# A change to a kernel

A Trainium2 kernel in Tile. Each change is traced through the code before it is run; then its result is given, and at the end why.

## The inputs

From the reference program:

~~~python
D_MODEL = 1024
BATCH = 1
SEQ = 256
DEPTH = 1
SB_HEADS = 8
SB_HEAD_DIM = 64
SB_WIDTH = SB_HEADS * SB_HEAD_DIM
DIFF_HEADS = 4
DIFF_HEAD_DIM = 64
DIFF_V_DIM = 2 * DIFF_HEAD_DIM
DIFF_QK_WIDTH = DIFF_HEADS * 2 * DIFF_HEAD_DIM
DIFF_V_WIDTH = DIFF_HEADS * DIFF_V_DIM
N_BRANCHES = 2
IN_WIDTH = 3 * SB_WIDTH + 2 * DIFF_QK_WIDTH + DIFF_V_WIDTH + N_BRANCHES * D_MODEL
Q_BLOCK = 128
N_EXPERTS = 32
TOP_K = 4
D_EXPERT = D_MODEL
SWIGLU_LIMIT = 7.0
SWIGLU_ALPHA = 1.702
RMS_EPS = 1e-6
N_MOD = 6
kernel_name = 'hybrid_sb_diffattn_moe_block'
_drawn_inputs = setup_inputs
def setup_inputs(seed: int = 0) -> dict:
    key = jax.random.key(seed)
    ks = jax.random.split(key, 24)
    D = D_MODEL
    L = DEPTH
    def nrm(k, shape, std):
        return jax.random.normal(k, shape, jnp.float32) * std
    return {
        'x': nrm(ks[0], (BATCH, SEQ, D), 1.0),
        'c': nrm(ks[1], (BATCH, D), 1.0),
        'w_mod': nrm(ks[2], (L, D, N_MOD * D), 0.5 * D ** -0.5),
        'b_mod': nrm(ks[3], (L, N_MOD * D), 0.01),
        'g_pre_mix': 1.0 + nrm(ks[4], (L, D), 0.05),
        'g_post_mix': 1.0 + nrm(ks[5], (L, D), 0.05),
        'w_in': nrm(ks[6], (L, D, IN_WIDTH), D ** -0.5),
        'lambda_q1': nrm(ks[7], (L, DIFF_HEAD_DIM), 0.1),
        'lambda_k1': nrm(ks[8], (L, DIFF_HEAD_DIM), 0.1),
        'lambda_q2': nrm(ks[9], (L, DIFF_HEAD_DIM), 0.1),
        'lambda_k2': nrm(ks[10], (L, DIFF_HEAD_DIM), 0.1),
        'g_subln': 1.0 + nrm(ks[11], (L, DIFF_V_DIM), 0.05),
        'w_branch_sb': nrm(ks[12], (L, SB_WIDTH, D), SB_WIDTH ** -0.5),
        'w_branch_diff': nrm(ks[13], (L, DIFF_V_WIDTH, D), DIFF_V_WIDTH ** -0.5),
        'w_out': nrm(ks[14], (L, D, D), D ** -0.5),
        'g_pre_ffn': 1.0 + nrm(ks[15], (L, D), 0.05),
        'g_post_ffn': 1.0 + nrm(ks[16], (L, D), 0.05),
        'w_router': nrm(ks[17], (L, D, N_EXPERTS), D ** -0.5),
        'b_router': nrm(ks[18], (L, N_EXPERTS), 0.01),
        'w_gate_up': nrm(ks[19], (L, N_EXPERTS, D, 2 * D_EXPERT), D ** -0.5),
        'b_gate_up': nrm(ks[20], (L, N_EXPERTS, 2 * D_EXPERT), 0.01),
        'w_down': nrm(ks[21], (L, N_EXPERTS, D_EXPERT, D), D_EXPERT ** -0.5),
        'b_down': nrm(ks[22], (L, N_EXPERTS, D), 0.01),
    }
def setup_inputs(seed=0):
    import zlib
    import numpy as np
    out = dict(_drawn_inputs(seed))
    spreads = {}
    factors = {'lambda_k1': 200.0,
     'lambda_q2': 8.0,
     'lambda_k2': 8.0,
     'g_post_ffn': 4.062,
     'b_router': 2.814,
     'b_gate_up': 8.0,
     'b_down': 8.0,
     'lambda_q1': 64.0}
    for name, (base, spread) in spreads.items():
        noise = np.random.default_rng([zlib.crc32(name.encode()), seed]).standard_normal(out[name].shape)
        drawn = base * np.exp(spread * noise) if base else spread * noise
        out[name] = __import__('jax').numpy.asarray(drawn.astype(out[name].dtype))
    for name, factor in factors.items():
        out[name] = (out[name] * factor).astype(out[name].dtype)
    return out
~~~

## The kernel

This version passes the check below. Parts that the changes do not touch are left out, as marked.

~~~python
from contextlib import ExitStack
import concourse.bass as bass
import concourse.tile as tile
from concourse import mybir
from concourse._compat import with_exitstack
FT = mybir.dt.float32
FR = mybir.dt.float32r
I32 = mybir.dt.int32
U32 = mybir.dt.uint32
AF = mybir.ActivationFunctionType
OP = mybir.AluOpType
AX = mybir.AxisListType
PSUM = bass.MemoryType.PSUM
D = 1024
S = 256
NK = D // 128
E = 32
TOPK = 4
EPS = 1e-6
LAM_INIT = 0.2
N_SPLIT = 2
EXP_LN = "natural_log_exp_and_others"
N_LATE = 6
CHUNKS = ((64, 32), (96, 32), (128, 64), (192, 64))
class Slots:
    def __init__(self, nc):
        self.nc = nc
        self.items = []
        self.queue = {}
        self.gone = set()
        self.pools = {}
        self.tiles = {}
        self.issued = 0
    def occupant(self, name, slot):
        self.queue.setdefault(slot, []).append(name)
    def add(self, src, shape, slot, pieces=1):
        self.items.append((src, shape, slot, pieces))
        self.occupant(len(self.items) - 1, slot)
        return len(self.items) - 1
    def ready(self, name, slot):
        q = self.queue[slot]
        at = q.index(name)
        return slot in self.pools and all(o in self.gone for o in q[:at])
    def pump(self):
        while self.issued < len(self.items):
            src, shape, slot, pieces = self.items[self.issued]
            if not self.ready(self.issued, slot):
                return
            t = self.pools[slot].tile([128] + list(shape), FT, name=f"w{slot}", tag=f"w{slot}")
            n = shape[0] // pieces
            for i in range(pieces):
                self.nc.sync.dma_start(t[:, i * n:(i + 1) * n], src[:, i * n:(i + 1) * n])
            self.tiles[self.issued] = t
            self.issued += 1
    def again(self, i, slot):
        src, shape, _, _ = self.items[i]
        self.tiles[i] = self.pools[slot].tile([128] + list(shape), FT, name=f"w{slot}", tag=f"w{slot}")
        self.nc.sync.dma_start(self.tiles[i], src)
    def data(self, name, slot, shape, dt=FT):
        assert self.ready(name, slot), name
        return self.pools[slot].tile(shape, dt, name=name, tag=f"w{slot}")
    def done(self, *names):
        self.gone.update(names)
        self.pump()
    def get(self, i):
        return self.tiles[i]
@with_exitstack
def hybrid_layer(ctx: ExitStack, tc: tile.TileContext, x, c, w_mod, b_mod, g_pre_mix, g_post_mix,
# ... lines 69 to 73 left out
    W = Slots(nc)
    def rows_of(src, q, n):
        return src[q * n * 128:(q + 1) * n * 128].rearrange("(k p) f -> p k f", p=128)
    def mod_item(g, q, slot):
        c0, width = MODS[g]
        n = 4096 // width
        i_mod.setdefault(g, []).append(W.add(rows_of(w_mod[0, :, c0:c0 + width], q, n), (n, width), slot,
                                             2 if g == "a" and q == 3 else 1))
    MODS = {"a": (0, 2048), "g": (2048, 1024), "h": (3072, 1024), "s": (4096, 1024), "f": (5120, 1024)}
    i_mod, i_win = {}, []
# ... lines 84 to 88 left out
    for g in range(10):
        if g in between:
            mod_item(*between[g], 1 if g % 2 else 3)
        i_win.append(W.add(w_in[0, :, g * 512:(g + 1) * 512].rearrange("(k p) f -> p k f", p=128), (8, 512),
                           win_slot[g], 4 if g == 0 else 1))
    for name, slot in (("sb", 4), ("df", 5), ("gt", 6), ("yT", 7)):
        W.occupant(name, slot)
# ... lines 96 to 100 left out
    def moe_slot():
        return order[(len(W.items) - i_moe) % len(order)]
    i_gu, i_dn = {}, {}
    for j in range(E + 1):
        if j < E:
            i_gu[j] = [W.add(rows_of(w_gate_up[0, j], q, 2), (2, 2048), moe_slot()) for q in range(4)]
        if j > 0:
            i_dn[j - 1] = [W.add(rows_of(w_down[0, j - 1], q, 4), (4, D), moe_slot(), 4 if j == E and q else 1)
                           for q in range(2)]
    early = ctx.enter_context(tc.tile_pool(name="early", bufs=1))
    for slot in range(8):
        W.pools[slot] = early
    keep = ctx.enter_context(tc.tile_pool(name="keep", bufs=1))
    small = ctx.enter_context(tc.tile_pool(name="small", bufs=2))
    nc.scalar.preload_act_table_set(EXP_LN)
    rows = keep.tile([89, 128], FT, name="rows")
# ... lines 117 to 124 left out
    xt = keep.tile([128, 2, D], FT, name="xt")
    nc.sync.dma_start(xt, x[0].rearrange("(t p) d -> p t d", p=128))
    W.pump()
    ident = keep.tile([128, 128], FT, name="ident")
# ... lines 129 to 131 left out
    ones = keep.tile([128, 128], FT, name="ones")
    nc.vector.memset(ones, 1.0)
    eps = keep.tile([128, 1], FT, name="eps")
    nc.vector.memset(eps, EPS)
    iota = keep.tile([128, S], FT, name="iota")
    nc.gpsimd.iota(iota, pattern=[[1, S]], base=0, channel_multiplier=0, allow_small_or_imprecise_dtypes=True)
    cols = keep.tile([128, 89], FT, name="cols")
    modc = keep.tile([128, 48], FT, name="modc")
    af = keep.tile([128, NK], FT, name="af")
    bcol = keep.tile([128, E * 16], FT, name="bcol")
    br = keep.tile([128, E], FT, name="br")
    nc.gpsimd.dma_start(br, bass.AP(tensor=b_router.tensor, offset=b_router.offset, ap=[[0, 128], [1, E]]))
    ggf = keep.tile([128, NK], FT, name="ggf")
    comb = keep.tile([128, 2, E], FT, name="comb")
    rank = keep.tile([128, 2, E], FT, name="rank")
    cnt = keep.tile([1, 2, E + 1], I32, name="cnt")
    rs = keep.tile([128, 2], FT, name="rs")
    m8 = keep.tile([128, 2, 8], FT, name="m8")
    oh = keep.tile([128, 2, TOPK, E], FT, name="oh")
    msk = keep.tile([128, 2, E], FT, name="msk")
    def col(name, n=NK):
        return cols[:, cuts[name]:cuts[name] + n]
    state_act = {}
    def rstd_of(ssum, n, name, w=1):
        r = small.tile([128, w], FT, name=name + "_r")
        nc.scalar.activation(r, ssum, AF.Ln, bias=eps, scale=1.0 / n)
        state_act["exp"] = nc.scalar.activation(r, r, AF.Exp, scale=-0.5)
        return r
    class Mod:
        def __init__(self, g, psp, sbp, mtag, ptag, stag):
            self.g, self.psp, self.sbp, self.ptag, self.stag = g, psp, sbp, ptag, stag
            self.c0, self.width = MODS[g]
            self.w = self.width // 4
            self.ps = psp.tile([128, self.w], FT, name="ps_mod", tag=mtag)
        def step(self, q):
            n = 4096 // self.width
            wt = W.get(i_mod[self.g][q])
            for kk in range(n):
                k = q * n + kk
                for s in range(4):
                    mm(self.ps[32 * s:32 * s + 32, :], cact[:, k, :], wt[:, kk, self.w * s:self.w * (s + 1)],
                       start=(k == 0), stop=(k == NK - 1), skip_group_check=True)
            W.done(i_mod[self.g][q])
        def spread(self, k):
            wt = W.get(i_mod[self.g][k // 4])[:, k % 4, :]
            if k == 0:
                self.acc = self.sbp.tile([128, self.width], FT, name="mod_acc", tag="macc", bufs=1)
                nc.vector.tensor_scalar(self.acc, wt, sg[:, k:k + 1], None, op0=OP.mult)
            else:
                nc.vector.scalar_tensor_tensor(self.acc, wt, sg[:, k:k + 1], self.acc, op0=OP.mult, op1=OP.add)
            if k % 4 == 3:
                W.done(i_mod[self.g][k // 4])
        def gather_spread(self):
            for s in range(4):
                mm(self.ps[32 * s:32 * s + 32, :], ones[:, :32], self.acc[:, self.w * s:self.w * (s + 1)],
                   start=True, stop=True, skip_group_check=True)
            self.finish()
        def finish(self):
            rw = self.sbp.tile([128, self.w], FT, name="mod_rows", tag=self.stag)
            nc.vector.tensor_copy(rw, self.ps)
            nj = self.w // 128
            pt = self.psp.tile([128, nj, 128], FT, name="ps_modt", tag=self.ptag)
# ... lines 194 to 201 left out
    def mod(m):
        return modc[:, 8 * m:8 * m + 8]
    def bcast_row(dst, colt, psp, ptag):
        for h in range(2):
            pb = psp.tile([128, 4, 128], FT, name="ps_bc", tag=ptag)
            for j in range(4):
                k = 4 * h + j
                nc.tensor.transpose(pb[:, j, :], colt[:, k:k + 1].to_broadcast([128, 128]), ident)
            nc.vector.tensor_copy(dst[h], pb.rearrange("p a b -> p (a b)"))
    left = ExitStack()
    mq = left.enter_context(tc.tile_pool(name="mixl", bufs=1))
    def close_left():
        left.close()
        W.pools[8] = W.pools[9] = ctx.enter_context(tc.tile_pool(name="late", bufs=1))
        W.pump()
    with tc.tile_pool(name="mix", bufs=1, side="right") as mp, \
            tc.tile_pool(name="work", bufs=3, side="right") as wk, \
            tc.tile_pool(name="psp", bufs=3, space=PSUM) as psp, tc.tile_pool(name="psa", bufs=4, space=PSUM) as psa, \
            tc.tile_pool(name="psm", bufs=1, space=PSUM) as psm:
        def proj_ps(shape, name):
            return psp.tile(shape, FT, name=name, tag="p")
        def att_ps(shape, name):
            return psa.tile(shape, FT, name=name, tag="a")
        def wk3(shape, name, dt=FT):
            return wk.tile(shape, dt, name=name, tag="tc", bufs=3)
        cact = mp.tile([128, NK, 32], FT, name="cact")
        wra = mp.tile([128, NK, E], FT, name="wra")
        cst = mp.tile([128, E], FT, name="cst")
        sumi = mp.tile([128, E], FT, name="sumi")
        nc.vector.tensor_reduce(sumi, ident.rearrange("p (s e) -> p e s", e=E), AX.X, OP.add)
        wr = mp.tile([128, NK, E], FT, name="wr")
        nc.gpsimd.dma_start(wr, w_router[0].rearrange("(k p) e -> p k e", p=128))
        nuinc = mp.tile([128, 128], FT, name="nuinc")
# ... lines 235 to 237 left out
        nones = mp.tile([128, 128], FT, name="nones")
        nc.vector.memset(nones, -1.0)
        dist = mp.tile([128, 384], FT, name="dist")
# ... lines 241 to 247 left out
        lv = mp.tile([128, 4, 64], FT, name="lv")
        for i, src in enumerate((lambda_q1, lambda_k1, lambda_q2, lambda_k2)):
            nc.gpsimd.dma_start(lv[:, i, :], bass.AP(tensor=src.tensor, offset=src.offset, ap=[[0, 128], [1, 64]]))
        pc = psm.tile([128, 128], FT, name="ps_c", tag="m")
        nc.tensor.transpose(pc[:, :89], rows, ident[:89, :89])
        nc.vector.tensor_copy(cols, pc[:, :89])
        sg = mp.tile([128, NK], FT, name="sg")
# ... lines 255 to 260 left out
        for t in range(2):
            ss = small.tile([128, 1], FT, name="ss")
# ... lines 263 to 273 left out
        W.done("y1")
        ma = Mod("a", psm, wk, "m", "m", "tc")
        for q in range(4):
            ma.step(q)
        ma.finish()
        am = mp.tile([128, NK], FT, name="am")
        nc.vector.scalar_tensor_tensor(am, mod(1), 1.0, col("g_pre_mix"), op0=OP.add, op1=OP.mult)
        hT = mq.tile([128, 2, NK, S], FR, name="hT", tag="hT")
# ... lines 282 to 287 left out
        def split(w):
            hi = mq.tile(list(w.shape), FR, name="whi", tag="wh", bufs=N_SPLIT)
            lo = mq.tile(list(w.shape), FR, name="wlo", tag="wl", bufs=N_SPLIT)
            nc.scalar.copy(hi, w)
            nc.vector.tensor_tensor(lo, w, hi.bitcast(FT), op=OP.subtract)
            return hi, lo
        def passes(w_pair, x_pair):
            return ((w_pair[0], x_pair[0]), (w_pair[0], x_pair[1]), (w_pair[1], x_pair[0]))
# ... lines 296 to 300 left out
        def split_ahead(n):
            while state["next"] < len(quarters) and len(ready) < n:
# ... lines 303 to 309 left out
                elif kind == "br":
                    w = wt[:, :, 256 * q:256 * q + 256]
                else:
                    w = wt[:, q // 2 * 2:q // 2 * 2 + 2, 512 * (q % 2):512 * (q % 2) + 512]
                ready.append(split(w))
# ... lines 315 to 317 left out
        def next_quarter():
            split_ahead(N_SPLIT)
            return ready.pop(0)
# ... lines 321 to 348 left out
        def to(dst, scale=None):
            def evac(f0, ps):
                if f0:
                    nc.vector.tensor_scalar(dst[:, f0:f0 + 2, :], ps, scale or 1.0, None, op0=OP.mult)
                else:
                    nc.scalar.activation(dst[:, f0:f0 + 2, :], ps, AF.Copy, scale=scale or 1.0)
            return evac
        data = {}
        def unit(u):
# ... lines 358 to 369 left out
            if g < 6:
                d = data["sb" if g < 3 else "df"][g % 3]
                if g % 3 == 2:
                    unit_V(g, q, d)
                else:
                    unit_T(g, q, to(d, None if g % 3 else 0.125))
            else:
                unit_T(g, q, to(data["gt"][:, 4 * (g - 6):4 * (g - 5), :]))
        sbt = {}
        def diagonal(t):
            dg = t.rearrange("p (a b) -> p a b", b=128)[:, 0:3:2, :]
            nc.gpsimd.affine_select(out=dg, in_=dg, pattern=[[0, 2], [1, 128]], compare_op=OP.is_gt, fill=0.0,
                                    base=0, channel_multiplier=-1)
        def sb_z(hp):
# ... lines 384 to 391 left out
            for s in range(2):
                ab = wk.tile([128, 384], FT, name="ab", tag="ta", bufs=4)
# ... lines 394 to 396 left out
                rm = wk.tile([128, 384], FT, name="rm", tag="tb", bufs=2)
                nc.vector.scalar_tensor_tensor(rm, pzs[s], 0.0, ab, op0=OP.max, op1=OP.add)
                diagonal(rm)
                rms.append(rm)
            sbt[hp] = (pzs, rms)
        def sb_c(hp):
            pzs, rms = sbt[hp]
            aTs = []
            for pz, rm in zip(pzs, rms):
                mm(pz, nuinc, rm, start=False, stop=False, skip_group_check=True)
                mm(pz[:, 128:256], nones, rm[:, 256:384], start=False, stop=True, skip_group_check=True)
                aT = wk3([128, 384], "aT")
                nc.scalar.activation(aT, pz, AF.Exp)
                diagonal(aT)
                aTs.append(aT)
            sbt[hp] = aTs
# ... lines 413 to 426 left out
        lp = mp.tile([128, 2, 64], FT, name="lp")
        nc.vector.tensor_tensor(lp, lv[:, 0:4:2, :], lv[:, 1:4:2, :], op=OP.mult)
        ls = mp.tile([128, 2], FT, name="ls")
        nc.vector.tensor_reduce(ls, lp, AX.X, OP.add)
        nc.scalar.activation(ls, ls, AF.Exp)
        lam = mp.tile([128, 1], FT, name="lam")
        nc.vector.tensor_tensor(lam, ls[:, 0:1], ls[:, 1:2], op=OP.subtract)
        nc.vector.tensor_scalar(lam, lam, LAM_INIT, None, op0=OP.add)
        gsub = mp.tile([128, 1], FT, name="gsub")
# ... lines 436 to 438 left out
        def df_z(h):
            qd, kd, _ = data["df"]
            slope = 2.0 ** (-2.0 * (h + 1))
            mx = small.tile([128, 2, 2], FT, name="mx")
            sm = small.tile([128, 2, 2], FT, name="sm")
# ... lines 444 to 449 left out
            for s in range(2):
                z = wk.tile([128, 384], FT, name="z", tag="ta", bufs=4)
                nc.vector.scalar_tensor_tensor(z, dist, slope, pzs[s], op0=OP.mult, op1=OP.add)
                for qb in range(2):
                    nc.vector.tensor_reduce(mx[:, s, qb:qb + 1], z[:, cut[qb]], AX.X, OP.max, negate=True)
                for qb in range(2):
                    nc.scalar.activation(z[:, cut[qb]], z[:, cut[qb]], AF.Exp, bias=mx[:, s, qb:qb + 1],
# ... lines 457 to 465 left out
        def df_o(h):
# ... lines 467 to 471 left out
            wT = wk.tile([128, 384], FT, name="wT", tag="tb", bufs=2)
# ... lines 473 to 479 left out
            sd = small.tile([128, 2], FT, name="sd")
# ... lines 481 to 483 left out
            for qb in range(2):
                nc.vector.tensor_scalar(od[:, qb, :], po[:, qb, :], r[:, qb:qb + 1], None, op0=OP.mult)
            dft[h] = od
            if h == 3:
                W.done("df")
        def df_t(h):
            od = dft[h]
            yd = data["yd"]
            pt = att_ps([128, S], "ps_ot")
            for qb in range(2):
                nc.tensor.transpose(pt[:, qb * 128:(qb + 1) * 128], od[:, qb, :], ident)
            nc.vector.tensor_scalar(yd[0][:, h, :], pt, gsub, None, op0=OP.mult)
            nc.vector.scalar_tensor_tensor(yd[1][:, h, :], pt, gsub, yd[0][:, h, :].bitcast(FT), op0=OP.mult,
                                           op1=OP.subtract)
        mods = {}
        def mod_step(g, k):
            if k == 0:
                mods[g] = Mod(g, psm, wk, "m", "m", "tc")
            mods[g].spread(k)
        def mod_part(g, q):
            if q == 0:
                mods[g] = Mod(g, psm, wk, "m", "m", "tc")
            mods[g].step(q)
            if q == 1:
                mods[g].finish()
        def mod_end(g):
            mods[g].gather_spread()
        def preload_exp_ln():
            nc.scalar.preload_act_table_set(EXP_LN)
        after = {}
        for u, f, *a in ((11, sb_z, 0), (12, sb_z, 1), (13, sb_c, 0), (14, sb_o, 0), (15, sb_c, 1), (16, sb_z, 2),
                         (16, sb_o, 1), (18, sb_c, 2), (18, sb_z, 3), (19, sb_o, 2), (20, sb_c, 3), (22, sb_o, 3),
                         (23, df_z, 0), (25, df_z, 1), (26, df_o, 0), (28, df_t, 0), (28, df_o, 1), (29, df_z, 2),
                         (31, df_t, 1), (31, df_z, 3), (32, df_o, 2), (34, df_o, 3), (35, df_t, 2), (37, df_t, 3)):
            after.setdefault(u, []).append((f, a))
        for i in range(16):
            after.setdefault(6 + i, []).append((mod_step, ("gh"[i // 8], i % 8)))
            if i % 8 == 7:
                after.setdefault(8 + i, []).append((mod_end, ("gh"[i // 8],)))
        for i in range(4):
            after.setdefault(25 + 3 * i, []).append((mod_part, ("sf"[i // 2], i % 2)))
        for u in range(40):
            unit(u)
            for f, a in after.get(u, []):
                f(*a)
        gt, ys, yd = data["gt"], data["ys"], data["yd"]
        with tc.issue_after(state_act["exp"].ins):
            for h in range(4):
                last = nc.scalar.activation(gt[:, 4 * h:4 * h + 4, :], gt[:, 4 * h:4 * h + 4, :], AF.Sigmoid)
        with tc.issue_after(last.ins):
            preload_exp_ln()
        gtm = [wk.tile([128, 512], FT, name="gtm", tag="ta", bufs=4) for _ in range(2)]
        ggm = mp.tile([128, NK], FT, name="ggm")
        nc.vector.tensor_tensor(ggm, mod(2), col("g_post_mix"), op=OP.mult)
        bcast_row(gtm, ggm, psa, "a")
        nc.vector.scalar_tensor_tensor(af, mod(4), 1.0, col("g_pre_ffn"), op0=OP.add, op1=OP.mult)
        nc.vector.tensor_tensor(wra, wr, af[:, :, None].to_broadcast([128, NK, E]), op=OP.mult)
        pcn = att_ps([128, E], "ps_cn")
        for k in range(NK):
            mm(pcn, mod(3)[:, k:k + 1].to_broadcast([128, 128]), wr[:, k, :], start=(k == 0), stop=(k == NK - 1))
        nc.vector.tensor_tensor(cst, pcn, br, op=OP.add)
        bg = wk3([128, 4, 128], "bg")
        nc.gpsimd.dma_start(bg, b_gate_up[0].rearrange("e (f p) -> (e f) p", p=128)
                            .rearrange("(j r) p -> r j p", r=128))
        pb = att_ps([128, 4, 128], "ps_bg")
        for j in range(4):
            nc.tensor.transpose(pb[:, j, :], bg[:, j, :], ident)
        nc.vector.tensor_copy(bcol, pb.rearrange("p a b -> p (a b)"))
        mg = mq.tile([128, 2, NK, S], FR, name="mg", tag="hT")
        for i2 in range(4):
            i0 = 2 * i2
            for b, y in enumerate((ys, yd)):
                wp = next_quarter()
                ps = proj_ps([128, 2, S], "ps_b")
                for a in range(2):
                    for k in range(4):
                        for i, (w, v) in enumerate(passes(wp, y)):
                            mm(ps[:, a, :], w[:, k, a * 128:(a + 1) * 128], v[:, k, :],
                               start=(k == 0 and i == 0), stop=(k == 3 and i == 2))
                g = gt[:, 8 * b + i0:8 * b + i0 + 2, :]
                nc.vector.tensor_tensor(g, ps, g, op=OP.mult)
            g0 = gt[:, i0:i0 + 2, :]
            nc.vector.tensor_tensor(g0, g0, g, op=OP.add)
            nc.scalar.copy(mg[:, 0, i0:i0 + 2, :], g0)
            nc.vector.tensor_tensor(mg[:, 1, i0:i0 + 2, :], g0, mg[:, 0, i0:i0 + 2, :].bitcast(FT), op=OP.subtract)
        W.done("gt", "yT")
        nc.vector.tensor_tensor(ggf, mod(5), col("g_post_ffn"), op=OP.mult)
        pso, pqs, xTs, tms, sss = {}, {}, {}, {}, {}
        pr = psm.tile([128, 2, E], FT, name="ps_r", tag="m")
        def out_unit(k2, h):
            if k2 == 0:
                for t in range(2):
                    pso[t, h] = att_ps([128, 512], "ps_out")
            wp = next_quarter()
            for t in range(2):
                for kk in range(2):
                    k = 2 * k2 + kk
                    for i, (w, a) in enumerate(passes(wp, (0, 1))):
                        mm(pso[t, h], mg[:, a, k, t * 128:(t + 1) * 128], w[:, kk, :],
                           start=(k == 0 and i == 0), stop=(k == NK - 1 and i == 2), skip_group_check=True)
        ss1 = small.tile([128, 2, 2], FT, name="ss1")
        ss2 = small.tile([128, 2, 2], FT, name="ss2")
        def out_half(t, h):
            if h == 0 and t:
                both = wk.tile([128, 2, 512], FT, name="tm2", tag="macc", bufs=1)
                tms[t, 0], tms[t, 1] = both[:, 0, :], both[:, 1, :]
            elif not t:
                tms[t, h] = wk.tile([128, 512], FT, name="tm", tag="ta", bufs=4)
            sq = wk3([128, 512], "sq")
            nc.scalar.activation(sq, pso[t, h], AF.Square, accum_out=ss1[:, h, t:t + 1])
            nc.vector.tensor_tensor(tms[t, h], pso[t, h], gtm[h], op=OP.mult)
        def total_rstd(ss, dst):
            st = small.tile([128, 2], FT, name="st")
            nc.vector.tensor_tensor(st, ss[:, 0, :], ss[:, 1, :], op=OP.add)
            nc.scalar.activation(dst, st, AF.Ln, bias=eps, scale=1.0 / D)
            nc.scalar.activation(dst, dst, AF.Exp, scale=-0.5)
        ro = small.tile([128, 2], FT, name="ro")
        def new_x(t, h):
            hs = slice(h * 512, (h + 1) * 512)
            nc.vector.scalar_tensor_tensor(xt[:, t, hs], tms[t, h], ro[:, t:t + 1], xt[:, t, hs], op0=OP.mult,
                                           op1=OP.add)
            sq = wk3([128, 512], "sqx")
            nc.scalar.activation(sq, xt[:, t, hs], AF.Square, accum_out=ss2[:, h, t:t + 1])
        def route_T(t, h):
            px = proj_ps([128, 4, 128], "ps_x1")
            for j in range(4):
                k = 4 * h + j
                nc.tensor.transpose(px[:, j, :], xt[:, t, k * 128:(k + 1) * 128], ident)
            xTs[t, h] = wk3([128, 4, 128], "xT")
            if h:
                nc.scalar.copy(xTs[t, h], px)
            else:
                nc.vector.tensor_copy(xTs[t, h], px)
        def route_mm(t, h):
            if h == 0:
                pqs[t] = proj_ps([128, 128], "ps_q")
            for s in range(4):
                mm(pqs[t][32 * s:32 * s + 32, :], wra[:, 4 * h + s, :], xTs[t, h][:, s, :], start=(h == 0),
                   stop=(h == 1), skip_group_check=True)
        def route_top(t):
            lq = wk3([128, 128], "lq")
            nc.vector.tensor_copy(lq, pqs[t])
            pl = proj_ps([128, E], "ps_l")
            mm(pl, lq, sumi, start=True, stop=True)
            lg = small.tile([128, E], FT, name="lg")
            nc.vector.scalar_tensor_tensor(lg, pl, rs[:, t:t + 1], cst, op0=OP.mult, op1=OP.add)
            ix = small.tile([128, 8], U32, name="ix")
            nc.vector.max(m8[:, t, :], lg)
            nc.vector.max_index(ix, m8[:, t, :], lg)
            ixf = small.tile([128, TOPK], FT, name="ixf")
            nc.vector.tensor_copy(ixf, ix[:, :TOPK])
            nc.vector.tensor_tensor(oh[:, t], iota[:, None, :E].to_broadcast([128, TOPK, E]),
                                    ixf[:, :, None].to_broadcast([128, TOPK, E]), op=OP.is_equal)
            nc.vector.tensor_reduce(msk[:, t, :], oh[:, t].rearrange("p j e -> p e j"), AX.X, OP.add)
        def route_rank(t):
            for i in range(t + 1):
                mm(pr[:, t, :], ones, msk[:, i, :], start=(i == 0), stop=False)
            mm(pr[:, t, :], nuinc, msk[:, t, :], start=False, stop=True)
            nc.vector.scalar_tensor_tensor(rank[:, t, :], pr[:, t, :], 1.0, msk[:, t, :], op0=OP.add, op1=OP.mult)
            nc.vector.tensor_scalar(rank[:, t, :], rank[:, t, :], -1.0, None, op0=OP.add)
        for k2 in range(4):
            for h in range(2):
                out_unit(k2, h)
                if k2 == 3:
                    for t in range(2):
                        out_half(t, h)
        close_left()
        total_rstd(ss1, ro)
        for t in range(2):
            for h in range(2):
                new_x(t, h)
                route_T(t, h)
                route_mm(t, h)
        total_rstd(ss2, rs)
        for t in range(2):
            route_top(t)
            route_rank(t)
    bf = mod(3)
    mk = ctx.enter_context(tc.tile_pool(name="moe", bufs=1, side="right"))
    wk = ctx.enter_context(tc.tile_pool(name="ework", bufs=1, side="right"))
    dram = ctx.enter_context(tc.tile_pool(name="dram", bufs=1, space=bass.MemoryType.DRAM))
    aov = mk.tile([128, 256], FT, name="aov")
    aov_far = dram.tile([128, 1280], FT, name="aov_far")
    rp = mk
    bd = wk.tile([2 * E, 512], FT, name="bd", tag="guo")
    for h in range(2):
        nc.gpsimd.dma_start(bd[h * E:(h + 1) * E, :], b_down[0, :, h * 512:(h + 1) * 512])
    psy = ctx.enter_context(tc.tile_pool(name="psy", bufs=1, space=PSUM))
    pst = ctx.enter_context(tc.tile_pool(name="pst", bufs=2, space=PSUM))
    yps = [[psy.tile([128, 512], FT, name=f"y{t}{h}") for h in range(2)] for t in range(2)]
    def counts_and_weights():
        pn = pst.tile([1, E], FT, name="ps_n", tag="t")
        for t in range(2):
            mm(pn, ones[:, 0:1], msk[:, t, :], start=(t == 0), stop=(t == 1))
        cf = rp.tile([1, E + 2], FT, name="cf")
        nc.vector.memset(cf, 0.0)
        nc.vector.tensor_copy(cf[:, 1:E + 1], pn)
        nc.vector.tensor_copy(cnt[:, 0, :], cf[:, 1:E + 2])
        nc.vector.tensor_reduce(cf[:, E + 1:E + 2], cf[:, 1:1 + N_LATE], AX.X, OP.max)
        nc.vector.memset(cf[:, 1:1 + N_LATE], 0.0)
        nc.vector.tensor_tensor(cnt[:, 1, :], cf[:, 0:E + 1], cf[:, 1:E + 2], op=OP.max)
        pw = rp.tile([128, 2, TOPK], FT, name="pw")
        ng = rp.tile([128, 2], FT, name="ng")
        nc.vector.tensor_scalar(ng, m8[:, :, 0], -1.0, None, op0=OP.mult)
        sm4 = rp.tile([128, 2], FT, name="sm4")
        for t in range(2):
            nc.scalar.activation(pw[:, t, :], m8[:, t, :TOPK], AF.Exp, bias=ng[:, t:t + 1], accum_out=sm4[:, t:t + 1])
        nc.vector.reciprocal(sm4, sm4)
        nc.vector.tensor_tensor(pw, pw, sm4[:, :, None].to_broadcast([128, 2, TOPK]), op=OP.mult)
        for t in range(2):
            nc.vector.tensor_tensor(oh[:, t], oh[:, t], pw[:, t, :, None].to_broadcast([128, TOPK, E]), op=OP.mult)
            nc.vector.tensor_reduce(comb[:, t, :], oh[:, t].rearrange("p j e -> p e j"), AX.X, OP.add)
    psg = ctx.enter_context(tc.tile_pool(name="psg", bufs=1, space=PSUM))
    def modulated(dst, src, k):
        if k % 2:
            nc.scalar.activation(dst, src, AF.Identity, bias=bf[:, k:k + 1], scale=af[:, k:k + 1])
        else:
            nc.vector.tensor_scalar(dst, src, af[:, k:k + 1], bf[:, k:k + 1], op0=OP.mult, op1=OP.add)
    def gather(experts, s0, C, tag):
        n = len(experts)
        p = wk.tile([128, 2, n, C], FT, name="p", tag="p")
        for t in range(2):
            for i, e in enumerate(experts):
                nc.vector.tensor_scalar(p[:, t, i, :], iota[:, s0:s0 + C], rank[:, t, e:e + 1], rs[:, t:t + 1],
                                        op0=OP.is_equal, op1=OP.mult)
        xe = wk.tile([128, NK, n, C], FT, name="xe", tag=tag)
        w = 2 if n * C > 128 else 4
        for k0 in range(0, NK, w):
            px = pst.tile([128, w, n * C], FT, name="ps_x", tag="t")
            for j in range(w):
                for t in range(2):
                    mm(px[:, j, :], xt[:, t, (k0 + j) * 128:(k0 + j + 1) * 128],
                       p[:, t].rearrange("p a b -> p (a b)"), start=(t == 0), stop=(t == 1))
            for j in range(w):
                k = k0 + j
                modulated(xe[:, k].rearrange("p a b -> p (a b)"), px[:, j, :], k)
        return xe
    def scatter_rows(e, s0, tag, bufs, C=64):
        n = 128 // C
        pw = wk.tile([128, 2, n, C], FT, name="pwt", tag="pwt")
        for t in range(2):
            nc.vector.tensor_scalar(pw[:, t], iota[:, None, s0:s0 + C].to_broadcast([128, n, C]),
                                    rank[:, t, e:e + 1], comb[:, t, e:e + 1], op0=OP.is_equal, op1=OP.mult)
        pp = pst.tile([128, S], FT, name="ps_s", tag="t")
        for t in range(2):
            nc.tensor.transpose(pp[:, t * 128:(t + 1) * 128], pw[:, t].rearrange("p a b -> p (a b)"), ident)
        st = wk.tile([128, S], FT, name="st_e", tag=tag, bufs=bufs)
        nc.scalar.copy(st, pp)
        return st
    def up_mm(e, C, xe, release=False):
        n = 128 // C
        nb = 4 // n
        pg = psg.tile([128, nb, 512], FT, name="ps_g", tag="g")
        for k in range(NK):
            wt = W.get(i_gu[e][k // 2])
            for b in range(nb):
                for s in range(n):
                    c0 = s * nb * 512 + b * 512
                    mm(pg[s * C:(s + 1) * C, b, :], xe[:, k, :], wt[:, k % 2, c0:c0 + 512],
                       start=(k == 0), stop=(k == NK - 1), skip_group_check=True)
            if release and k % 2:
                W.done(i_gu[e][k // 2])
        return pg
    def up_out(pg, b, tag, bufs):
        gu = wk.tile([128, 512], FT, name="gu", tag=tag, bufs=bufs)
        if b % 2:
            nc.vector.tensor_copy(gu, pg[:, b, :])
        else:
            nc.scalar.copy(gu, pg[:, b, :])
        return gu
    def up_act(e, C, b, gu, act):
        pt = pst.tile([128, 4, 128], FT, name="ps_t", tag="t")
        for j in range(4):
            nc.tensor.transpose(pt[:, j, :], gu[:, j * 128:(j + 1) * 128], ident)
        gate = wk.tile([128, 4, 64], FT, name="gate", tag="gate")
        up = wk.tile([128, 4, 64], FT, name="up", tag="up")
        sig = act[:, 4 * b:4 * b + 4, :]
        for m, dst in enumerate((gate, up)):
            b0 = e * 16 + 8 * m
            if C == 64:
                nc.vector.tensor_tensor(dst, pt[:, :, 64 * m:64 * m + 64],
                                        bcol[:, b0 + 4 * b:b0 + 4 * b + 4, None].to_broadcast([128, 4, 64]),
                                        op=OP.add)
            else:
                bias = bcol[:, b0:b0 + 8].rearrange("p (s j) -> p j s", j=4)
                nc.vector.tensor_tensor(dst.rearrange("p j (s c) -> p j s c", c=C),
                                        pt[:, :, 64 * m:64 * m + 64].rearrange("p j (s c) -> p j s c", c=C),
                                        bias[:, :, :, None].to_broadcast([128, 4, 2, C]), op=OP.add)
        nc.vector.tensor_scalar(gate, gate, 7.0, None, op0=OP.min)
        nc.scalar.activation(sig, gate, AF.Sigmoid, scale=1.702)
        nc.vector.tensor_scalar(up, up, 7.0, -7.0, op0=OP.min, op1=OP.max)
        nc.vector.scalar_tensor_tensor(up, up, 1.0, gate, op0=OP.add, op1=OP.mult)
        nc.vector.tensor_tensor(sig, sig, up, op=OP.mult)
    def down_32(e, act, tag):
        pd = pst.tile([128, 512], FT, name="ps_d", tag="t")
        for k in range(NK):
            wt = W.get(i_dn[e][k // 4])
            a = act[:, k % 4, (k // 4) * 32:(k // 4) * 32 + 32]
            for h in range(2):
                c0 = 64 * h + 32 * (k % 2)
                mm(pd[c0:c0 + 32, :], a, wt[:, k % 4, h * 512:(h + 1) * 512], start=(k < 2), stop=(k >= NK - 2),
                   skip_group_check=True)
        dn = wk.tile([128, 512], FT, name="dn", tag=tag)
        nc.vector.tensor_copy(dn, pd)
        return dn
    def down(e, C, act, tag, release=False):
        nj = C // 8
        pd = pst.tile([128, 512], FT, name="ps_d", tag="t")
        for k in range(NK):
            wt = W.get(i_dn[e][k // 4])
            a = act[:, k % nj, (k // nj) * C:(k // nj) * C + C]
            for h in range(2):
                mm(pd[64 * h:64 * h + C, :], a, wt[:, k % 4, h * 512:(h + 1) * 512],
                   start=(k == 0), stop=(k == NK - 1), skip_group_check=True)
            if release and k % 4 == 3:
                W.done(i_dn[e][k // 4])
        dn = wk.tile([128, 512], FT, name="dn", tag=tag)
        if e < E - 1:
            nc.vector.tensor_copy(dn, pd)
        else:
            state_act["down"] = nc.scalar.copy(dn, pd)
        return dn
    def more_scatter(e, i, a):
        s0, C = CHUNKS[i]
        st = scatter_rows(e, s0, "so", 1, C)
        scatter(down(e, C, a, "guo") if C == 64 else down_32(e, a, "guo"), st)
    def scatter(dn, st, first=False):
        for t in range(2):
            for h in range(2):
                mm(yps[t][h], st[64 * h:64 * h + 64, t * 128:(t + 1) * 128], dn[64 * h:64 * h + 64, :],
                   start=first, stop=False, skip_group_check=True)
    def scatter_bias():
        c2 = wk.tile([128, 2, 2, E], FT, name="c2", tag="pwt")
        nc.vector.tensor_copy(c2, comb[:, :, None, :].to_broadcast([128, 2, 2, E]))
        pct = pst.tile([2 * E, S], FT, name="ps_ct", tag="t")
        for t in range(2):
            nc.tensor.transpose(pct[:, t * 128:(t + 1) * 128], c2[:, t].rearrange("p a e -> p (a e)"), ident)
        ct = wk.tile([2 * E, S], FT, name="ct", tag="so")
        nc.vector.tensor_copy(ct, pct)
        for t in range(2):
            for h in range(2):
                mm(yps[t][h], ct[h * E:(h + 1) * E, t * 128:(t + 1) * 128], bd[h * E:(h + 1) * E, :], start=False,
                   stop=False, skip_group_check=True)
    def chunk_act(i, write):
        s0, C = CHUNKS[i]
        if i == 0:
            return aov.rearrange("p (j m) -> p j m", m=64), None
        a = wk.tile([128, C // 8, 64], FT, name="ao", tag="xo")
        far = aov_far[:, (s0 - 96) * 8:(s0 - 96 + C) * 8].rearrange("p (j m) -> p j m", m=64)
        if not write:
            nc.scalar.dma_start(a, far)
        return a, far
    def more_down(e, i, count):
        s0, C = CHUNKS[i]
        with tc.If(count > s0):
            more_scatter(e, i, chunk_act(i, False)[0])
            if i + 1 < len(CHUNKS):
                more_down(e, i + 1, count)
    def more_up(e, i, count):
        s0, C = CHUNKS[i]
        with tc.If(count > s0):
            xo = gather([e], s0, C, "xo")[:, :, 0, :] if i else pairs[e // 2][:, :, e % 2, 64:96]
            pg = up_mm(e, C, xo)
            a, far = chunk_act(i, True)
            for b in range(C // 32):
                up_act(e, C, b, up_out(pg, b, "guo", 1), a)
            if far is not None:
                nc.scalar.dma_start(far, a)
            if i + 1 < len(CHUNKS):
                more_up(e, i + 1, count)
    def all_more(e, i, count):
        s0, C = CHUNKS[i]
        with tc.If(count > s0):
            if i == 0:
                for q in range(4):
                    W.again(i_gu[e][q], redo_slots[q])
                for q in range(2):
                    W.again(i_dn[e][q], redo_slots[4 + q])
            pg = up_mm(e, C, gather([e], s0, C, "xo")[:, :, 0, :])
            a = wk.tile([128, C // 8, 64], FT, name="ao", tag="xo")
            for b in range(C // 32):
                up_act(e, C, b, up_out(pg, b, "guo", 1), a)
            more_scatter(e, i, a)
            if i + 1 < len(CHUNKS):
                all_more(e, i + 1, count)
    def load_count(i, j):
        return nc.values_load(cnt[0:1, i, j:j + 1], min_val=0, max_val=S)
    last = [W.items[k][2] for k in i_dn[E - 1]]
    redo_slots = [i for i in order if i not in last]
    pairs, acts, sts, dns = {}, {}, {}, {}
    def gather_pair(j):
        pairs[j // 2] = gather([j, j + 1], 0, 64 if j < N_LATE else 96, "xe")
    for j in range(E):
        if j % 2 == 0:
            gather_pair(j)
        pg = up_mm(j, 64, pairs[j // 2][:, :, j % 2, 0:64], j < N_LATE)
        gus = [up_out(pg, b, "gu", 2) for b in range(2)]
        if j == 0:
            counts_and_weights()
        if j >= 2:
            scatter(dns[j - 2], sts[j - 2], j == 2)
        if j == 3:
            scatter_bias()
        if j:
            dns[j - 1] = down(j - 1, 64, acts[j - 1], "dn", j <= N_LATE)
        acts[j] = wk.tile([128, 8, 64], FT, name="act", tag="act", bufs=2)
        for b in range(2):
            up_act(j, 64, b, gus[b], acts[j])
        sts[j] = scatter_rows(j, 0, "st_e", 2)
        if j >= N_LATE:
            with tc.If(load_count(1, j) > 64):
                if j > N_LATE:
                    more_down(j - 1, 0, load_count(0, j - 1))
                more_up(j, 0, load_count(0, j))
        W.done(*(i_gu[j] if j >= N_LATE else []), *(i_dn[j - 1] if j > N_LATE else []))
    scatter(dns[E - 2], sts[E - 2])
    gtf = wk.tile([128, 2, 512], FT, name="gtf", tag="xe")
    gtf = [gtf[:, h, :] for h in range(2)]
    bcast_row(gtf, ggf, pst, "t")
    with tc.If(load_count(1, E) > 64):
        more_down(E - 1, 0, load_count(0, E - 1))
        for e in range(N_LATE):
            all_more(e, 0, load_count(0, e))
    dns[E - 1] = down(E - 1, 64, acts[E - 1], "dn")
    with tc.issue_after(state_act["down"].ins):
        nc.scalar.preload_act_table_set(EXP_LN)
    scatter(dns[E - 1], sts[E - 1])
    for t in range(2):
        ss = small.tile([128, 2], FT, name="sso")
        tmp, sq = (W.pools[i].tile([128, 2, 512], FT, name="fin", tag=f"w{i}") for i in redo_slots[2 * t:2 * t + 2])
        for h in range(2):
            nc.scalar.activation(sq[:, h, :], yps[t][h], AF.Square, accum_out=ss[:, h:h + 1])
            nc.vector.tensor_tensor(tmp[:, h, :], yps[t][h], gtf[h], op=OP.mult)
        sa = small.tile([128, 1], FT, name="sa")
        nc.vector.tensor_tensor(sa, ss[:, 0:1], ss[:, 1:2], op=OP.add)
        r = rstd_of(sa, D, "rz")
        for h in range(2):
            hs = slice(h * 512, (h + 1) * 512)
            nc.vector.scalar_tensor_tensor(tmp[:, h, :], tmp[:, h, :], r, xt[:, t, hs], op0=OP.mult, op1=OP.add)
            eng = nc.sync if h else nc.scalar
            eng.dma_start(out[0, t * 128:(t + 1) * 128, hs], tmp[:, h, :])
_INS = ['x', 'c', 'w_mod', 'b_mod', 'g_pre_mix', 'g_post_mix', 'w_in', 'lambda_q1', 'lambda_k1', 'lambda_q2',
        'lambda_k2', 'g_subln', 'w_branch_sb', 'w_branch_diff', 'w_out', 'g_pre_ffn', 'g_post_ffn', 'w_router',
        'b_router', 'w_gate_up', 'b_gate_up', 'w_down', 'b_down']
_OUTS = [((1, S, D), 'float32')]
def kernel(**inputs):
    import numpy as _np
    import concourse.bacc as _bacc
    import concourse.tile as _tile
    from concourse import mybir as _mybir
    from concourse.bass_utils import run_bass_kernel_spmd as _run
    nc = _bacc.Bacc("TRN2", target_bir_lowering=False, num_devices=1)
    arrays, args = {}, []
    for name in _INS:
        a = _np.ascontiguousarray(inputs[name])
        arrays[f"in_{name}_dram"] = a
        args.append(nc.dram_tensor(f"in_{name}_dram", a.shape, _mybir.dt.from_np(a.dtype), kind="ExternalInput").ap())
    for i, (shape, dtype) in enumerate(_OUTS):
        dt = _mybir.dt.from_np(_np.dtype(dtype))
        args.append(nc.dram_tensor(f"out_{i}_dram", shape, dt, kind="ExternalOutput").ap())
    with _tile.TileContext(nc) as tc:
        hybrid_layer(tc, *args)
    r = _run(nc, [arrays], core_ids=[0])
    got = tuple(r.results[0][f"out_{i}_dram"] for i in range(len(_OUTS)))
    return got[0]
~~~

## The check

Each version is built for the chip and then run in the instruction-level simulator with its race detector on. The run must end, and the outputs must be finite and agree with the reference within bounds. A version can fail by a data race, a semaphore race, a deadlock, NaN or inf, wrong values, a read of memory that it has not written, or a refusal by the build. The simulator fills memory that was never written with NaN and refuses most reads of bytes that still belong to an earlier tile. Tile gives a tile its slot at its first write; tiles of one tag take their slots in the order in which the code first writes them, while other ready work may be reordered; a deadlock over slots is found when the kernel is built.

## Change 1, to the kernel above

~~~diff
--- before.py
+++ after.py
@@ -681,7 +681,9 @@
         nc.vector.tensor_copy(cnt[:, 0, :], cf[:, 1:E + 2])
         nc.vector.tensor_reduce(cf[:, E + 1:E + 2], cf[:, 1:1 + N_LATE], AX.X, OP.max)
         nc.vector.memset(cf[:, 1:1 + N_LATE], 0.0)
-        nc.vector.tensor_tensor(cnt[:, 1, :], cf[:, 0:E + 1], cf[:, 1:E + 2], op=OP.max)
+        nc.vector.tensor_tensor(cf[:, 0:E], cf[:, 0:E], cf[:, 1:E + 1], op=OP.max)
+        nc.vector.tensor_copy(cnt[:, 1, :E], cf[:, 0:E])
+        nc.vector.tensor_tensor(cnt[:, 1, E - 1:E], cf[:, E - 1:E], cf[:, E + 1:E + 2], op=OP.max)
         pw = rp.tile([128, 2, TOPK], FT, name="pw")
         ng = rp.tile([128, 2], FT, name="ng")
         nc.vector.tensor_scalar(ng, m8[:, :, 0], -1.0, None, op0=OP.mult)
@@ -870,40 +872,45 @@
         return nc.values_load(cnt[0:1, i, j:j + 1], min_val=0, max_val=S)
     last = [W.items[k][2] for k in i_dn[E - 1]]
     redo_slots = [i for i in order if i not in last]
-    pairs, acts, sts, dns = {}, {}, {}, {}
+    pairs, gus, acts, sts, dns = {}, {}, {}, {}, {}
     def gather_pair(j):
         pairs[j // 2] = gather([j, j + 1], 0, 64 if j < N_LATE else 96, "xe")
+    def activate(j):
+        acts[j] = wk.tile([128, 8, 64], FT, name="act", tag="act")
+        for b in range(2):
+            up_act(j, 64, b, gus[j][b], acts[j])
     for j in range(E):
-        if j % 2 == 0:
-            gather_pair(j)
-        pg = up_mm(j, 64, pairs[j // 2][:, :, j % 2, 0:64], j < N_LATE)
-        gus = [up_out(pg, b, "gu", 2) for b in range(2)]
-        if j == 0:
-            counts_and_weights()
         if j >= 2:
             scatter(dns[j - 2], sts[j - 2], j == 2)
         if j == 3:
             scatter_bias()
+        if j % 2 == 0:
+            gather_pair(j)
         if j:
+            activate(j - 1)
+        pg = up_mm(j, 64, pairs[j // 2][:, :, j % 2, 0:64], j < N_LATE)
+        gus[j] = [up_out(pg, b, "gu", 2) for b in range(2)]
+        if j == 0:
+            counts_and_weights()
+        else:
+            sts[j - 1] = scatter_rows(j - 1, 0, "st_e", 2)
             dns[j - 1] = down(j - 1, 64, acts[j - 1], "dn", j <= N_LATE)
-        acts[j] = wk.tile([128, 8, 64], FT, name="act", tag="act", bufs=2)
-        for b in range(2):
-            up_act(j, 64, b, gus[b], acts[j])
-        sts[j] = scatter_rows(j, 0, "st_e", 2)
         if j >= N_LATE:
             with tc.If(load_count(1, j) > 64):
                 if j > N_LATE:
                     more_down(j - 1, 0, load_count(0, j - 1))
                 more_up(j, 0, load_count(0, j))
+                if j == E - 1:
+                    more_down(j, 0, load_count(0, j))
+                    for e in range(N_LATE):
+                        all_more(e, 0, load_count(0, e))
         W.done(*(i_gu[j] if j >= N_LATE else []), *(i_dn[j - 1] if j > N_LATE else []))
+    activate(E - 1)
     scatter(dns[E - 2], sts[E - 2])
     gtf = wk.tile([128, 2, 512], FT, name="gtf", tag="xe")
     gtf = [gtf[:, h, :] for h in range(2)]
     bcast_row(gtf, ggf, pst, "t")
-    with tc.If(load_count(1, E) > 64):
-        more_down(E - 1, 0, load_count(0, E - 1))
-        for e in range(N_LATE):
-            all_more(e, 0, load_count(0, e))
+    sts[E - 1] = scatter_rows(E - 1, 0, "st_e", 2)
     dns[E - 1] = down(E - 1, 64, acts[E - 1], "dn")
     with tc.issue_after(state_act["down"].ins):
         nc.scalar.preload_act_table_set(EXP_LN)
~~~

### Trace

1. Hunks.
- Hunk 1, `counts_and_weights`: the single max into `cnt[:, 1, :]` becomes an in-place max on `cf[:, 0:E]`, a copy into `cnt[:, 1, :E]`, and a max into `cnt[:, 1, E - 1:E]`. Touches `cf` [1, 34] fp32 and `cnt` [1, 2, 33] int32, all on VectorE.
- Hunk 2a: `gus` becomes a dict; new `activate(j)` makes `acts[j]` with tag "act" and no `bufs=2` (pool "ework" has bufs=1).
- Hunk 2b: loop order becomes scatter(j-2), scatter_bias, gather_pair, activate(j-1), up_mm(j), up_out, scatter_rows(j-1), down(j-1). Tags gu (2), st_e (2), dn, p, xe, pwt, so, guo; PSUM tags t (2), g (1), banks of `yps`.
- Hunk 2c: `more_down(E-1)` and all `all_more(e)` move inside the If of trip 31; `W.again` touches `redo_slots`, `W.tiles`; `aov`, `aov_far`.
- Hunk 2d: `activate(E - 1)` and `scatter_rows(E - 1)` after the loop; the If on `load_count(1, E)` is removed.

2. Hunk 1, values. After the memsets: cf[0]=0, cf[1..6]=0, cf[7..32]=n6..n31, cf[33]=max(n0..n5). New cf[i]=max(cf[i], cf[i+1]) for i=0..31, provided each element is read before it is overwritten. Does the overlap corrupt it? The output is the same range as in0; in1 lies one element above. The Trainium skill, "VectorE: DVE Perf Modes", warns that overlap goes wrong when a 2-port mode engages, and gives fp32 `tensor_tensor` only 1×. One ascending stream reads cf[i+1] before writing it. So cnt[1][6]=max(0, n6), cnt[1][7]=max(n6, n7), cnt[1][31]=max(n30, n31), then widened with cf[33]. That last condition covers more_down(30), more_up(31), more_down(31) and all_more(0..5). Whether the builder accepts a partly overlapping operand the Trainium skill does not say for this form; it stays a small risk.

3. `cnt[:, 1, 32]` is now never written. Its only reader was `load_count(1, E)`, removed; `load_count(1, j)` runs j=6..31. `cnt[:, 0]` is copied before the in-place max. `cf` and `cnt` both start at partition 0, so the quadrant hang does not arise. No unwritten read.

4. Tag "act" with one slot. Trip j: activate(j-1) writes acts[j-1]; the previous tile acts[j-2] was last read by `down(j - 2, ...)` in trip j-1, earlier in program order. Trip 1: acts[0] written, read by down(0) in trip 1. After the loop acts[31] follows down(30) of trip 31. One slot suffices with no cycle.

5. Tag "gu", two slots. gus[j-1][0..1] fill both; activate(j-1) reads them through the transposes in `up_act`; only after that does `up_out` of trip j write gus[j]. gus[31] survives the If of trip 31, because code inside uses "guo". `pg` (tag g, one slot) is drained by `up_out` in the same trip, before the If asks for tag g. Closed by the order `activate(j - 1)` before `up_out`.

6. Tags dn, st_e, pwt, so. dns[j-2] is read by scatter at the top of trip j; dns[j-1] is written later in trip j. sts[j-1] is written in trip j and read in trip j+1; sts[30] is read after the loop, then sts[31] written. `comb` is first written in trip 0 by `counts_and_weights`; first new-order read is scatter_rows(0) in trip 1. Trip 2: `scatter(..., j == 2)` still opens `yps` with start, ahead of scatter_bias (trip 3) and every If (trip 6 on). `bd` under "guo" is read in trip 3, before any other "guo" tile.

7. Tag "xe". pairs[j//2] is written at even j after its predecessor's last reader, up_mm(j-1) or `more_up(j-1, 0)` in trip j-1's If. `gtf` takes the slot after trip 31. Nothing reads pairs[15] later; all_more gathers into "xo".

8. `aov` inside trip 31: more_down(30) reads it, more_up(31) writes it, more_down(31) reads it, all in one If in program order. more_down(31) needs i_dn[31] loaded. Items go gu0, gu1, dn0, gu2, dn1, …, gu31, dn30, dn31. `redo_slots[4 + q]` needs six slots besides the two in `last`, and `order` is defined in left-out lines. With 8 slots, dn31's predecessors are dn29's tiles, released at the end of trip 30; with 10, earlier items. So `W.get(i_dn[31])` finds tiles issued before the If, and up_mm(31), down(30) already needed eight-slot spans of this kind in trips 7 to 30 only six at once; eight live tiles now fit eight slots.

9. `W.again` moved ahead of `W.done` of trip 31. Slots in `redo_slots` hold gu31 (4) and dn30 (2). Their last readers: up_mm(31), down(30), more_down(30), more_up(31), all before all_more in program order. `again` does not consult `ready`; it allocates a tile of tag `w{slot}`, which waits for release of the old tile. The old tile is written outside the If and now last read inside the same If in which the new tile is allocated. Previously the old tiles' readers ended in an earlier If. Does the release come inside the block? Tile schedules an If as one unit, and the release of a tile written outside must hold also when the branch is skipped. If the release is placed after the whole If, the new tile in the one-slot tag (`early`, `late` have bufs=1) waits for a release that waits for the If to end: a slot cycle at build. In the passing code every tag allocated within an If ("xo", "guo", "so", "p", "pwt", "gate", "up", t, g, w-slots) has its outer predecessor finished before the If opens; pairs, read inside, is never replaced inside. So this pattern is new. The printed lines do not show how the builder places this release.

10. Values if it builds. `W.tiles` for i_gu[e], i_dn[e], e<6, are replaced; nothing reads them later. down(31) after the loop uses `last` slots, untouched by `again`. The `fin` tiles follow the If on `redo_slots`. `yps` accumulates with start=False in any order; the sum is the same. Removed If takes only its own block boundary; data dependencies stay tracked by Tile. `preload_act_table_set` still follows `state_act["down"]`. SBUF shrinks by one 2 KiB act slot; PSUM unchanged.

11. Weighing. Steps 2 to 8 and 10 close on the printed order. The open item is step 9: weight slots whose occupants, allocated outside, are read inside trip 31's If and then reallocated inside it by `W.again`. A tile living across the If boundary can be released only at that boundary as one unit, which gives a certain cycle at build if so; if the release follows the last reader inside the block, the version passes. The partial overlap in hunk 1 ranks below. The forecast is a slot deadlock found at build, with a pass the next most likely.

Verdict before the run: it deadlocks (chance of passing: 42 in 100).

### Result

The version deadlocked.

~~~text
DeadlockException: Deadlock detected!
Tile w6_19593 (needed by I-19588, BassTileConditionalBlock from kernel.py::858) is waiting for a slot of tag 'w6' (without tag= or offset=, a tile's tag is its name) of pool 'early' (bufs=1); all of that tag's slots are held by w6_18169.
If the tiles on a line above must be live at the same time, raise bufs= for their tag or give some of them another tag.
  line 951, in kernel: with _tile.TileContext(nc) as tc:
~~~

## Trying a fix

Step 9 found this: w6_18169 is a weight tile filled before trip 31's If and read inside it, while w6_19593 is the one `W.again` asks for within that same BassTileConditionalBlock, I-19588. With bufs=1, `all_more` needs a later block.

~~~diff
--- before.py
+++ after.py
@@ -903,7 +903,8 @@
                 if j == E - 1:
                     more_down(j, 0, load_count(0, j))
-                    for e in range(N_LATE):
-                        all_more(e, 0, load_count(0, e))
         W.done(*(i_gu[j] if j >= N_LATE else []), *(i_dn[j - 1] if j > N_LATE else []))
+    with tc.If(load_count(1, E - 1) > 64):
+        for e in range(N_LATE):
+            all_more(e, 0, load_count(0, e))
     activate(E - 1)
     scatter(dns[E - 2], sts[E - 2])
~~~

Trip 31's If now ends before the block that reallocates w6 and other redo slots, so w6's old tile can be released between the two. `cnt[:, 1, 31]` already includes the maximum of the first six counts, so the second condition is sufficient. `more_down(31)` stays folded in, with its down weights already issued. The remaining risks are the overlapping in-place max and a fault hidden by the deadlock; neither looks strong. Chance of passing: 86 in 100.

The patched version passed the check.

The pass confirms that ending trip 31's block before `all_more` removes the slot cycle; the patched version was not run on a chip. The message does not say which weights w6_18169 holds, and `order`, on which that depends, is left out of the printed code. The cause's "that same BassTileConditionalBlock" is false: line 858 is `with tc.If(count > s0):` in `all_more`, nested inside trip 31's block. The patch cures the fault. It gives up only the folding of `all_more`; `more_down(31)` stays folded. No run tested the in-place max alone.

## Why change 1 failed

A tile written outside a conditional block and read inside it, nested blocks included, is released only when that block ends. A tile made inside can hand its slot on within the block, as the `xo` tiles of `all_more` do. The message names a block nested in trip 31's block as the waiter, and the pass with two blocks bears the rule out. Before the change, the readers of the redo slots ended in trip 31's block, and `all_more` stood in a later one.

On a chip. The build stops while the instructions are being ordered, so no program exists and nothing reaches a chip.

The trace in hindsight. Step 9 decided it, and its open doubt about where the release falls is settled by the message and by the pass of the patched version. The waiter is the nested If of `all_more`, a level that step 9 did not separate from the trip-31 block. Steps 8 and 9 rested on the left-out `order`: the claim that `redo_slots` hold exactly gu31 (4) and dn30 (2) assumes an order of eight slots, which is not printed. Step 2's doubt about the overlapping in-place max on `cf` is settled for the check: the patched version keeps that line, builds and passes. Step 3 holds too: the second block reads `load_count(1, E - 1)`, which is written, and column 32 stays unread.

To carry over. When code inside a `tc.If` allocates a tile of some tag, check whether that same block, nested blocks included, reads tiles written outside it that hold all of the tag's slots; with `bufs=1` one such tile is enough. If so, that block, or one nested in it, waits for a slot that only the end of the enclosing block frees.
